# A change to a kernel

A Trainium2 kernel in Tile. Each change is traced through the code before it is run; then its result is given, and at the end why.

## The inputs

From the reference program:

~~~python
D_MODEL = 1024
BATCH = 1
SEQ = 512
DEPTH = 2
HEAD_DIM = 64
ATTN_GROUPS = ((128, 1), (512, 4), (2048, 16))
N_GROUPS = len(ATTN_GROUPS)
HEADS_PER_GROUP = 6
N_ATTN_HEADS = N_GROUPS * HEADS_PER_GROUP
ATTN_WIDTH = N_ATTN_HEADS * HEAD_DIM
ATTN_OUT_WIDTH = HEADS_PER_GROUP * HEAD_DIM
NUM_BUCKETS = 32
MAX_DISTANCE = 2048
RET_HEADS = 4
RET_QK_DIM = 256
RET_V_DIM = 2 * RET_QK_DIM
RET_QK_WIDTH = RET_HEADS * RET_QK_DIM
RET_V_WIDTH = RET_HEADS * RET_V_DIM
RET_CHUNK = 128
ROPE_BASE = 10000.0
D_FF = -(-8 * D_MODEL // (3 * 256)) * 256
ALPHA = (2 * DEPTH) ** 0.25
BETA = (8 * DEPTH) ** -0.25
LN_EPS = 1e-5
GN_EPS = 1e-5
SPLIT_SIZES = (ATTN_WIDTH, ATTN_WIDTH, ATTN_WIDTH,
               RET_QK_WIDTH, RET_QK_WIDTH, RET_V_WIDTH, RET_V_WIDTH,
               D_MODEL, D_MODEL)
IN_COLS = sum(SPLIT_SIZES)
SPLIT_POINTS = tuple(int(v) for v in np.cumsum(SPLIT_SIZES)[:-1])
kernel_name = "hybrid_dilated_attn_retention_deepnorm"
def setup_inputs(seed: int = 0) -> dict:
    key = jax.random.key(seed)
    ks = jax.random.split(key, 14)
    f32 = jnp.float32
    def nrm(k, shape, scale):
        return jax.random.normal(k, shape, f32) * scale
    return {
        "x": nrm(ks[0], (BATCH, SEQ, D_MODEL), 1.0),
        "rel_bias": nrm(ks[1], (NUM_BUCKETS, N_ATTN_HEADS), 0.2),
        "w_in": nrm(ks[2], (DEPTH, D_MODEL, IN_COLS), D_MODEL ** -0.5),
        "b_in": nrm(ks[3], (DEPTH, IN_COLS), 0.02),
        "w_attn_proj": nrm(ks[4], (DEPTH, ATTN_OUT_WIDTH, D_MODEL), BETA * ATTN_OUT_WIDTH ** -0.5),
        "w_ret_proj": nrm(ks[5], (DEPTH, RET_V_WIDTH, D_MODEL), BETA * RET_V_WIDTH ** -0.5),
        "w_out": nrm(ks[6], (DEPTH, D_MODEL, D_MODEL), BETA * D_MODEL ** -0.5),
        "ln1_g": 1.0 + nrm(ks[7], (DEPTH, D_MODEL), 0.02),
        "ln1_b": nrm(ks[8], (DEPTH, D_MODEL), 0.02),
        "w_ffn_gate": nrm(ks[9], (DEPTH, D_MODEL, D_FF), D_MODEL ** -0.5),
        "w_ffn_up": nrm(ks[10], (DEPTH, D_MODEL, D_FF), D_MODEL ** -0.5),
        "w_ffn_down": nrm(ks[11], (DEPTH, D_FF, D_MODEL), BETA * D_FF ** -0.5),
        "ln2_g": 1.0 + nrm(ks[12], (DEPTH, D_MODEL), 0.02),
        "ln2_b": nrm(ks[13], (DEPTH, D_MODEL), 0.02),
    }
def setup_inputs(seed=0):
    import zlib
    import numpy as np
    out = dict(_drawn_inputs(seed))
    spreads = {}
    factors = {'rel_bias': 8.0, 'b_in': 8.0}
    for name, (base, spread) in spreads.items():
        noise = np.random.default_rng([zlib.crc32(name.encode()), seed]).standard_normal(out[name].shape)
        drawn = base * np.exp(spread * noise) if base else spread * noise
        out[name] = __import__('jax').numpy.asarray(drawn.astype(out[name].dtype))
    for name, factor in factors.items():
        out[name] = (out[name] * factor).astype(out[name].dtype)
    return out
~~~

## The kernel

This version passes the check below.

~~~python
import math
from collections import deque
from contextlib import ExitStack
import numpy as np
import concourse.bass as bass
import concourse.tile as tile
from concourse import mybir
from concourse._compat import with_exitstack
F32 = mybir.dt.float32
F32R = mybir.dt.float32r
AF = mybir.ActivationFunctionType
ALU = mybir.AluOpType
PSUM = bass.MemoryType.PSUM
DRAM = bass.MemoryType.DRAM
P = 128
S = 512
D = 1024
KD = D // P
NI = S // P
DEPTH = 2
HD = 64
HPG = 6
NG = 3
GW = HPG * HD
AW = NG * GW
NB = 32
MAXD = 2048
RH = 4
RQ = 256
RV = 512
FF = 2816
COLS = 11648
C_QA, C_KA, C_VA = 0, AW, 2 * AW
C_QR = 3 * AW
C_KR = C_QR + RH * RQ
C_VR = C_KR + RH * RQ
C_GR = C_VR + RH * RV
C_GA = C_GR + RH * RV
C_GB = C_GA + D
ALPHA = (2 * DEPTH) ** 0.25
EPS = 1e-5
NEG = -1e30
L0, L1 = 383, 255
FPARTS = ((0, 6), (6, 14), (14, 22))
@with_exitstack
def hybrid_kernel(ctx, tc, x, rel_bias, w_in, b_in, w_attn_proj, w_ret_proj, w_out,
                  ln1_g, ln1_b, w_ffn_gate, w_ffn_up, w_ffn_down, ln2_g, ln2_b,
                  c_cos, c_sin, c_dec, c_hot, c_id, out):
    nc = tc.nc
    pe, act, dve, pool = nc.tensor, nc.scalar, nc.vector, nc.gpsimd
    keep = ctx.enter_context(tc.tile_pool(name="keep", bufs=1))
    rawp = ctx.enter_context(tc.tile_pool(name="rawp", bufs=3))
    wp = ctx.enter_context(tc.tile_pool(name="wp", bufs=5))
    opp = ctx.enter_context(tc.tile_pool(name="opp", bufs=12))
    wk = ctx.enter_context(tc.tile_pool(name="wk", bufs=4))
    sm = ctx.enter_context(tc.tile_pool(name="sm", bufs=4))
    bcp = ctx.enter_context(tc.tile_pool(name="bcp", bufs=2))
    drp = ctx.enter_context(tc.tile_pool(name="drp", bufs=1, space=DRAM))
    psm = ctx.enter_context(tc.tile_pool(name="psm", bufs=5, space=PSUM))
    psx = ctx.enter_context(tc.tile_pool(name="psx", bufs=3, space=PSUM))
    ident = keep.tile([P, P], F32, name="ident")
    cos = keep.tile([P, S], F32, name="cos")
    sin = keep.tile([P, S], F32, name="sin")
    mhalf = keep.tile([P, 1], F32, name="mhalf")
    xh = keep.tile([P, KD, S], F32R, name="xh")
    xl = keep.tile([P, KD, S], F32R, name="xl")
    yaT = keep.tile([P, NG, S], F32, name="yaT")
    dve.memset(mhalf, -0.5)
    def mm(ps, a, b, start, stop):
        pe.matmul(ps, lhsT=a, rhs=b, start=start, stop=stop)
    def mm3(ps, ah, al, bh, bl, start, stop):
        mm(ps, ah, bh, start, False)
        mm(ps, ah, bl, False, False)
        mm(ps, al, bh, False, stop)
    def psum_m():
        return psm.tile([P, S], F32, tag="mm", name="ps")
    def psum_x():
        return psx.tile([P, S], F32, tag="aux", name="px")
    def hilo(src, hi, lo):
        act.copy(out=hi, in_=src)
        dve.tensor_tensor(out=lo, in0=src, in1=hi.bitcast(F32), op=ALU.subtract)
    def raw_load(src, a, b):
        r = rawp.tile([P, 2048], F32, tag="raw", name="raw")
        v = r[:, : a * b].rearrange("p (a b) -> p a b", a=a)
        nc.sync.dma_start(v, src)
        return v
    def unit(v):
        a, b = v.shape[1], v.shape[2]
        h = wp.tile([P, 1024], F32R, tag="whi", name="whi")
        l = wp.tile([P, 1024], F32R, tag="wlo", name="wlo")
        h = h[:, : a * b].rearrange("p (a b) -> p a b", a=a)
        l = l[:, : a * b].rearrange("p (a b) -> p a b", a=a)
        hilo(v, h, l)
        return h, l
    def rows(w):
        return w.rearrange("(k p) c -> p k c", p=P)
    def slot(name="op"):
        return opp.tile([P, 2, S], F32R, tag="op", name=name)
    def bcast(src, n):
        b = bcp.tile([P, S], F32, tag="bc", name="bc")
        pool.dma_start(b[:, :n], src.partition_broadcast(P))
        return b[:, :n]
    def rstd_of(var):
        ve = sm.tile([P, 1], F32, tag="ve", name="ve")
        y = sm.tile([P, 1], F32, tag="ry", name="ry")
        t = sm.tile([P, 1], F32, tag="rt", name="rt")
        dve.tensor_scalar(ve, var, EPS, None, op0=ALU.add)
        pool.tensor_tensor(out=y, in0=ve, in1=mhalf, op=ALU.pow)
        dve.scalar_tensor_tensor(out=t, in0=y, scalar=ve, in1=y, op0=ALU.mult, op1=ALU.mult)
        dve.tensor_scalar(t, t, -0.5, 1.5, op0=ALU.mult, op1=ALU.add)
        dve.tensor_tensor(out=y, in0=y, in1=t, op=ALU.mult)
        return y
    def to_xT(src, i):
        def one(hf):
            px = psum_x()
            for d in range(4):
                pe.transpose(px[:, d * P:(d + 1) * P], src[:, (4 * hf + d) * P:(4 * hf + d + 1) * P], ident)
            pv = px.rearrange("p (d t) -> p d t", d=4)
            hilo(pv, xh[:, 4 * hf:4 * hf + 4, i * P:(i + 1) * P], xl[:, 4 * hf:4 * hf + 4, i * P:(i + 1) * P])
        return [lambda hf=hf: one(hf) for hf in range(2)]
    side, rate, credit = deque(), [1.0], [0.0]
    def tick():
        if side:
            credit[0] += rate[0]
            while side and credit[0] >= 1.0:
                credit[0] -= 1.0
                side.popleft()()
    def pace(ticks):
        rate[0], credit[0] = len(side) / ticks, 0.0
    def drain():
        while side:
            side.popleft()()
    def nothing():
        pass
    def wstat(u, cols, halves=False):
        ps = psum_m()
        h, l = u
        for k in range(KD):
            mm3(ps, h[:, k, cols], l[:, k, cols], xh[:, k], xl[:, k], k == 0, k == KD - 1)
            tick()
        return ps
    def wstat_halves(us):
        pss = [psum_m() for _ in us]
        for t in range(2):
            ts_ = slice(t * 256, (t + 1) * 256)
            for (h, l), ps in zip(us, pss):
                for k in range(KD):
                    mm3(ps[:, ts_], h[:, k], l[:, k], xh[:, k, ts_], xl[:, k, ts_], k == 0, k == KD - 1)
                    tick()
        return pss
    def xstat(units, n, st, evict, token_outer=False):
        ks = [(u, kk) for u in units for kk in range(u[0].shape[1])]
        nk = len(ks)
        def one(ps, j, i):
            (h, l), kk = ks[j]
            sh, sl = st(j, i)
            mm(ps, sh, h[:, kk], j == 0, False)
            mm(ps, sh, l[:, kk], False, False)
            mm(ps, sl, h[:, kk], False, j == nk - 1)
            tick()
        if token_outer:
            for i in range(NI):
                ps = psum_m()[:, :n]
                for j in range(nk):
                    one(ps, j, i)
                evict(i, ps)
        else:
            pss = [psum_m()[:, :n] for _ in range(NI)]
            for j in range(nk):
                for i in range(NI):
                    one(pss[i], j, i)
                    if j == nk - 1:
                        evict(i, pss[i])
    def x_tok(k, i):
        return xh[:, k, i * P:(i + 1) * P], xl[:, k, i * P:(i + 1) * P]
    def x_res(k, r):
        return xh[:, k, r::4], xl[:, k, r::4]
    nc.sync.dma_start(ident, c_id)
    with tc.tile_pool(name="init", bufs=1) as ip:
        xt = ip.tile([P, NI, D], F32, name="xt")
        for i in range(NI):
            nc.sync.dma_start(xt[:, i], x[i * P:(i + 1) * P])
        pool.dma_start(cos, c_cos)
        pool.dma_start(sin, c_sin)
        for i in range(NI):
            for f in to_xT(xt[:, i], i):
                f()
        hot = ip.tile([NB + 1, L0 + 2 * L1], F32, name="hot")
        tab = ip.tile([NB + 1, NG * HPG], F32, name="tab")
        bv = ip.tile([HPG, L0 + 2 * L1], F32, name="bv")
        pool.dma_start(hot, c_hot)
        dve.memset(tab[NB:NB + 1], NEG)
        pool.dma_start(tab[:NB], rel_bias)
        bias_d = drp.tile([HPG, L0 + 2 * L1], F32, name="bias_d")
        for g, (o, n) in enumerate(((0, L0), (L0, L1), (L0 + L1, L1))):
            px = psum_x()
            mm(px[:HPG, :n], tab[:, g * HPG:(g + 1) * HPG], hot[:, o:o + n], True, True)
            dve.tensor_copy(bv[:, o:o + n], px[:HPG, :n])
        pool.dma_start(bias_d, bv)
        bias_r = drp.tile([P, HPG * (L0 + 2 * L1)], F32, name="bias_r")
        pool.dma_start(bias_r, bias_d.rearrange("h n -> (h n)").partition_broadcast(P))
    spill = drp.tile([S, D], F32, name="spill")
    bflat = bias_r[:]
    def toeplitz(h, off, n):
        return bass.AP(tensor=bflat.tensor, offset=bflat.offset + h * (L0 + 2 * L1) + off + P - 1,
                       ap=[[HPG * (L0 + 2 * L1) - 1, P], [1, n]])
    def quarter_units(w, c0, n):
        units = []
        for kq in range(2):
            r = raw_load(w[:, 4 * kq:4 * kq + 4, c0:c0 + n], 4, n)
            units += [unit(r[:, 0:2]), unit(r[:, 2:4])]
        return units
    def attention_pair(hp, qk, v, yp, aw, bias):
        h0 = 2 * hp
        y = yp.tile([P, 2, NI, P], F32, tag="y", name="y", bufs=2)
        nm = sm.tile([P, 2, NI, 2], F32, tag="nm", name="nm", bufs=2)
        ls = sm.tile([P, 2, NI, 2], F32, tag="ls", name="ls", bufs=2)
        work = {}
        def scores(i, od, hh):
            pr, tk = slice(hh * HD, (hh + 1) * HD), slice(i * P, (i + 1) * P)
            px = psum_x()
            j0 = 1 if od == 0 and i == 0 else 0
            n0 = j0 * P
            if od == 0:
                mm(px[:, n0:2 * P], qk[0][pr, 0, tk], qk[0][pr, 1, (i - 1 + j0) * P:(i + 1) * P], True, True)
            else:
                for j in range(2):
                    mm(px[:, j * P:(j + 1) * P], qk[1 + j][pr, 0, tk], qk[1 + j][pr, 1, tk], True, True)
            s = aw.tile([P, 2 * P], F32, tag="s", name="s")
            m_, l_ = nm[:, od, i, hh:hh + 1], ls[:, od, i, hh:hh + 1]
            dve.tensor_tensor_reduce(out=s[:, n0:], in0=px[:, n0:2 * P], in1=bias[hh][:, od, n0:],
                                     scale=-1.0, scalar=3e38, op0=ALU.add, op1=ALU.min, accum_out=m_)
            act.activation(out=s[:, n0:], in_=s[:, n0:], func=AF.Exp, bias=m_, scale=-1.0, accum_out=l_)
            work[i, od, hh] = (px, s, j0)
        def turn(i, od, hh):
            px, s, j0 = work[i, od, hh]
            for j in range(j0, 2):
                pe.transpose(px[:, (2 + j) * P:(3 + j) * P], s[:, j * P:(j + 1) * P], ident)
            sT = aw.tile([P, 2 * P], F32, tag="sT", name="sT")
            act.copy(out=sT[:, j0 * P:], in_=px[:, (2 + j0) * P:])
            work[i, od, hh] = (px, sT, j0)
        def values(i, od, hh):
            px, sT, j0 = work.pop((i, od, hh))
            cs = slice((h0 + hh) * HD, (h0 + hh + 1) * HD)
            vs = (v[0][:, i - 1, cs] if i else None, v[0][:, i, cs]) if od == 0 else (v[1][:, i, cs], v[2][:, i, cs])
            for j in range(j0, 2):
                mm(px[:, :HD], sT[:, j * P:(j + 1) * P], vs[j], j == j0, j == 1)
            dve.tensor_copy(y[:, od, i, hh * HD:(hh + 1) * HD], px[:, :HD])
        fa = sm.tile([P, 2, NI, 2], F32, tag="fa", name="fa", bufs=2)
        def weigh():
            exd = drp.tile([S, 4], F32, tag="exd", name="exd", bufs=2)
            exd2 = drp.tile([S, 2], F32, tag="exd2", name="exd2", bufs=2)
            pk = sm.tile([P, NI, 4], F32, tag="pk", name="pk", bufs=2)
            pool.tensor_copy(pk[:, :, 0:2], nm[:, 1])
            pool.tensor_copy(pk[:, :, 2:4], ls[:, 1])
            pool.dma_start(exd.rearrange("(l r) c -> l r c", r=4), pk)
            qb = sm.tile([P, NI, 4], F32, tag="qb", name="qb", bufs=2)
            pool.dma_start(qb, exd.rearrange("(i p) c -> p i c", p=P))
            mn = sm.tile([P, NI, 2], F32, tag="mn", name="mn", bufs=2)
            ea = sm.tile([P, 2, NI, 2], F32, tag="ea", name="ea", bufs=2)
            wa = sm.tile([P, NI, 2], F32, tag="wa", name="wa", bufs=2)
            wb = sm.tile([P, NI, 2], F32, tag="wb", name="wb", bufs=2)
            ma, mb = nm[:, 0], qb[:, :, 0:2]
            dve.tensor_tensor(out=mn, in0=ma, in1=mb, op=ALU.min)
            dve.tensor_tensor(out=ea[:, 0], in0=mn, in1=ma, op=ALU.subtract)
            dve.tensor_tensor(out=ea[:, 1], in0=mn, in1=mb, op=ALU.subtract)
            act.activation(out=ea, in_=ea, func=AF.Exp)
            dve.tensor_tensor(out=wa, in0=ea[:, 0], in1=ls[:, 0], op=ALU.mult)
            dve.tensor_tensor(out=wb, in0=ea[:, 1], in1=qb[:, :, 2:4], op=ALU.mult)
            dve.tensor_tensor(out=wa, in0=wa, in1=wb, op=ALU.add)
            dve.reciprocal(out=wa, in_=wa)
            dve.tensor_tensor(out=wb, in0=ea[:, 1], in1=wa, op=ALU.mult)
            pool.dma_start(exd2.rearrange("(i p) c -> p i c", p=P), wb)
            pool.dma_start(fa[:, 1], exd2.rearrange("(l r) c -> l r c", r=4))
            dve.tensor_tensor(out=fa[:, 0], in0=ea[:, 0], in1=wa, op=ALU.mult)
        def scale(od):
            yv = y[:, od].rearrange("p i (h e) -> p i h e", h=2)
            pool.tensor_tensor(out=yv, in0=yv, in1=fa[:, od].unsqueeze(3).to_broadcast([P, NI, 2, HD]), op=ALU.mult)
        def place(od):
            px = psum_x()
            for i in range(NI):
                pe.transpose(px[:, i * P:(i + 1) * P], y[:, od, i], ident)
            if od == 0:
                act.copy(out=yaT[:, hp], in_=px)
            else:
                yr = yaT[:, hp].rearrange("p (l r) -> p r l", r=4)
                dve.tensor_tensor(out=yr, in0=yr, in1=px.rearrange("p (r l) -> p r l", r=4), op=ALU.add)
        blocks = [(i, od, hh) for i in range(NI) for od in range(2) for hh in range(2)]
        ops = []
        for t in range(len(blocks) + 2):
            for lag, f in ((2, values), (1, turn), (0, scores)):
                if 0 <= t - lag < len(blocks):
                    ops.append(lambda f=f, b=blocks[t - lag]: f(*b))
        ops.append(weigh)
        tail = [lambda: (scale(0), scale(1)), nothing, nothing, lambda: place(0), nothing, lambda: place(1)]
        return ops, tail
    for ly in range(DEPTH):
        w_l = rows(w_in[ly])
        b_l = b_in[ly]
        bT = sm.tile([P, COLS // P], F32, tag="bT", name="bT", bufs=2)
        braw = sm.tile([COLS // P, P], F32, tag="braw", name="braw", bufs=1)
        pool.dma_start(braw, b_l.rearrange("(a b) -> a b", b=P))
        def bias_cols(bT=bT, braw=braw):
            px = psum_x()
            pe.transpose(px[:, :COLS // P], braw, ident[:COLS // P, :COLS // P])
            dve.tensor_copy(bT, px[:, :COLS // P])
        side.append(bias_cols)
        def bcol(c):
            return bT[:, c // P:c // P + 1]
        heads = [{} for _ in range(RH)]
        def rotary(h):
            rot = []
            for c0 in (C_QR + h * RQ, C_KR + h * RQ):
                r = raw_load(w_l[:, :, c0:c0 + RQ], KD, RQ)
                prod = []
                for t in range(2):
                    ps = wstat(unit(r[:, :, t * P:(t + 1) * P]), slice(0, P))
                    pr = []
                    for tb in (cos, sin):
                        m = wk.tile([P, S], F32, tag="w2", name="rp")
                        dve.scalar_tensor_tensor(out=m, in0=ps, scalar=bcol(c0 + t * P), in1=tb, op0=ALU.add, op1=ALU.mult)
                        pr.append(m)
                    prod.append(pr)
                (t1c, t1s), (t2c, t2s) = prod
                pool.tensor_tensor(out=t1c, in0=t1c, in1=t2s, op=ALU.subtract)
                pool.tensor_tensor(out=t1s, in0=t1s, in1=t2c, op=ALU.add)
                pair = []
                for src in (t1c, t1s):
                    o_ = slot("rot")
                    hilo(src, o_[:, 0], o_[:, 1])
                    pair.append(o_)
                rot.append(pair)
            heads[h]["q"], heads[h]["k"] = rot
        def ret_values(h):
            c0 = C_VR + h * RV
            bb = bcast(b_l[c0:c0 + RV], RV)
            vr = [slot("vr") for _ in range(NI)]
            def ev(i, ps):
                t = wk.tile([P, S], F32, tag="w2", name="vt")
                dve.tensor_tensor(out=t, in0=ps, in1=bb, op=ALU.add)
                hilo(t, vr[i][:, 0], vr[i][:, 1])
            xstat(quarter_units(w_l, c0, RV), RV, x_tok, ev)
            heads[h]["v"] = vr
        with tc.tile_pool(name="attn", bufs=1) as ap_, tc.tile_pool(name="attw", bufs=3) as aw:
            v = []
            for g in range(NG):
                c0 = C_VA + g * GW
                vg = ap_.tile([P, NI, GW], F32, name=f"v{g}")
                bb = bcast(b_l[c0:c0 + GW], GW)
                def ev(i, ps, vg=vg, bb=bb):
                    dve.tensor_tensor(out=vg[:, i], in0=ps, in1=bb, op=ALU.add)
                xstat(quarter_units(w_l, c0, GW), GW, x_tok if g == 0 else x_res, ev, token_outer=(g == 0))
                if g == 0:
                    drain()
                v.append(vg)
            tail = []
            for hp in range(HPG // 2):
                bias = []
                for hh in range(2):
                    h = 2 * hp + hh
                    b = aw.tile([P, 2, 2 * P], F32, tag="bias", name="bias")
                    pool.dma_start(b[:, 0], toeplitz(h, 0, 2 * P))
                    pool.dma_start(b[:, 1, :P], toeplitz(h, L0, P))
                    pool.dma_start(b[:, 1, P:], toeplitz(h, L0 + L1, P))
                    bias.append(b)
                qk = []
                pace(2 * NG * KD)
                for g in range(NG):
                    c = g * GW + hp * P
                    r = rawp.tile([P, 2048], F32, tag="raw", name="raw")
                    r = r.rearrange("p (k q c) -> p k q c", k=KD, q=2)
                    nc.sync.dma_start(r[:, :, 0], w_l[:, :, C_QA + c:C_QA + c + P])
                    nc.sync.dma_start(r[:, :, 1], w_l[:, :, C_KA + c:C_KA + c + P])
                    t = opp.tile([P, 2, S], F32, tag="op", name="qk")
                    for j in range(2):
                        cc = (C_QA, C_KA)[j] + c
                        ps = wstat(unit(r[:, :, j]), slice(0, P))
                        o_, i_ = t[:, j], ps
                        if g:
                            o_ = o_.rearrange("p (r l) -> p r l", r=4)
                            i_ = i_.rearrange("p (l r) -> p r l", r=4)
                        dve.tensor_scalar(o_, i_, bcol(cc), (HD ** -0.5, 1.0)[j], op0=ALU.add, op1=ALU.mult)
                    qk.append(t)
                drain()
                ops, t_ = attention_pair(hp, qk, v, ap_, aw, bias)
                side.extend(ops[:16] + tail + ops[16:])
                tail = t_
            side.extend([nothing] * 14 + tail)
            pace(4 * KD + KD * NI)
            rotary(0)
            ret_values(0)
            drain()
        with tc.tile_pool(name="ret", bufs=1) as rp:
            acc = rp.tile([P, KD, S], F32, name="acc")
            wr_l = rows(w_ret_proj[ly])
            def ret_scores(h):
                dec = rp.tile([P, S], F32, tag="dec", name="dec", bufs=2)
                pool.dma_start(dec, c_dec[h])
                pa, pb, pc = slot("pa"), slot("pb"), slot("pc")
                spots = ((pa, 0), (pb, 0), (pc, 0), (pb, 384))
                heads[h]["p"] = spots
                def one(j):
                    n = S - j * P
                    ps = psum_x()[:, :n]
                    for d in range(2):
                        k_, q_ = heads[h]["k"][d], heads[h]["q"][d]
                        mm3(ps, k_[:, 0, j * P:(j + 1) * P], k_[:, 1, j * P:(j + 1) * P],
                            q_[:, 0, j * P:], q_[:, 1, j * P:], d == 0, d == 1)
                    t = wk.tile([P, S], F32, tag="w2", name="pt")
                    dve.tensor_tensor(out=t[:, :n], in0=ps, in1=dec[:, :n], op=ALU.mult)
                    sl, o = spots[j]
                    hilo(t[:, :n], sl[:, 0, o:o + n], sl[:, 1, o:o + n])
                return [lambda j=j: one(j) for j in range(NI)]
            def ret_outputs(h):
                ys = [rp.tile([P, RV], F32, tag="yb", name="yb", bufs=4) for _ in range(NI)]
                heads[h]["y"] = ys
                def one(i):
                    po = psum_x()
                    for j in range(i + 1):
                        sl, o = heads[h]["p"][j]
                        o += (i - j) * P
                        vr = heads[h]["v"][j]
                        mm3(po, sl[:, 0, o:o + P], sl[:, 1, o:o + P], vr[:, 0], vr[:, 1], j == 0, j == i)
                    st = sm.tile([P, 6], F32, tag="st", name="st")
                    mv = sm.tile([P, 2], F32, tag="mv", name="mv")
                    dve.bn_stats(out=st, in_=po)
                    dve.bn_aggr(out=mv, in_=st)
                    rs = rstd_of(mv[:, 1:2])
                    dve.tensor_scalar(ys[i], po, mv[:, 0:1], rs, op0=ALU.subtract, op1=ALU.mult)
                return [lambda i=i: one(i) for i in range(NI)]
            def ret_gates(h):
                c0 = C_GR + h * RV
                bb = bcast(b_l[c0:c0 + RV], RV)
                gs = [rp.tile([P, RV], F32, tag="gs", name="gs", bufs=4) for _ in range(NI)]
                def ev(i, ps):
                    dve.tensor_tensor(out=gs[i], in0=ps, in1=bb, op=ALU.add)
                    act.activation(out=gs[i], in_=gs[i], func=AF.Silu)
                xstat(quarter_units(w_l, c0, RV), RV, x_tok, ev)
                heads[h]["g"] = gs
            def ret_turn(h):
                ys, gs = heads[h]["y"], heads[h]["g"]
                for i in range(NI):
                    pool.tensor_tensor(out=ys[i], in0=ys[i], in1=gs[i], op=ALU.mult)
                yt = heads[h]["yt"] = []
                def one(t):
                    px = psum_x()
                    for i in range(NI):
                        pe.transpose(px[:, i * P:(i + 1) * P], ys[i][:, t * P:(t + 1) * P], ident)
                    o_ = slot("yt")
                    hilo(px, o_[:, 0], o_[:, 1])
                    yt.append(o_)
                return [lambda t=t: one(t) for t in range(NI)]
            def ret_proj_unit(h, d2):
                r = raw_load(wr_l[:, 4 * h:4 * h + 4, d2 * 512:(d2 + 1) * 512], 4, 512)
                return [unit(r[:, :, q * 256:(q + 1) * 256]) for q in range(2)]
            def ret_proj(h, u, e):
                ps = psum_m()
                cs = slice(e * P, (e + 1) * P)
                yt = heads[h]["yt"]
                for t in range(NI):
                    mm3(ps, u[0][:, t, cs], u[1][:, t, cs], yt[t][:, 0], yt[t][:, 1], t == 0, t == NI - 1)
                    tick()
                return ps
            def ret_proj_all(h):
                for d2 in range(2):
                    for q, u in enumerate(ret_proj_unit(h, d2)):
                        for e in range(2):
                            d = 4 * d2 + 2 * q + e
                            ps = ret_proj(h, u, e)
                            if h == 0:
                                act.copy(out=acc[:, d], in_=ps)
                            else:
                                dve.tensor_tensor(out=acc[:, d], in0=acc[:, d], in1=ps, op=ALU.add)
            for h in range(RH):
                if h:
                    side.extend([nothing] * 8 + ret_turn(h - 1))
                    pace(4 * KD)
                    rotary(h)
                    drain()
                    side.extend([nothing] * 2)
                    ops = ret_scores(h)
                    ret_proj_all(h - 1)
                    side.extend(ops)
                    pace(KD * NI)
                    ret_values(h)
                    drain()
                    side.extend(ret_outputs(h))
                else:
                    side.extend(ret_scores(h) + [nothing] * 2 + ret_outputs(h))
                pace(KD * NI)
                ret_gates(h)
                drain()
            side.extend([nothing] * 8 + ret_turn(RH - 1))
            ya = []
            for t in range(NG):
                o_ = slot("ya")
                hilo(yaT[:, t], o_[:, 0], o_[:, 1])
                ya.append(o_)
            wa_l = rows(w_attn_proj[ly])
            mg = []
            pace(4 * KD)
            for dp in range(KD // 2):
                ra = raw_load(w_l[:, :, C_GA + dp * 256:C_GA + (dp + 1) * 256], KD, 256)
                rb = raw_load(w_l[:, :, C_GB + dp * 256:C_GB + (dp + 1) * 256], KD, 256)
                sg = []
                for r, c in ((ra, C_GA), (rb, C_GB)):
                    for e in range(2):
                        ps = wstat(unit(r[:, :, e * P:(e + 1) * P]), slice(0, P))
                        t = wk.tile([P, S], F32, tag="w2", name="sg")
                        act.activation(out=t, in_=ps, func=AF.Sigmoid, bias=bcol(c + (2 * dp + e) * P))
                        sg.append(t)
                drain()
                ua = unit(raw_load(wa_l[:, :, dp * 256:(dp + 1) * 256], NG, 256))
                ur = unit(raw_load(wr_l[:, 4 * RH - 4:, dp * 256:(dp + 1) * 256], 4, 256))
                for e in range(2):
                    d = 2 * dp + e
                    cs = slice(e * P, (e + 1) * P)
                    ps = psum_m()
                    for t in range(NG):
                        mm3(ps, ua[0][:, t, cs], ua[1][:, t, cs], ya[t][:, 0], ya[t][:, 1], t == 0, t == NG - 1)
                    sa, sb = sg[e], sg[2 + e]
                    dve.tensor_tensor(out=sa, in0=sa, in1=ps, op=ALU.mult)
                    ps = ret_proj(RH - 1, ur, e)
                    dve.tensor_tensor(out=acc[:, d], in0=acc[:, d], in1=ps, op=ALU.add)
                    pool.tensor_tensor(out=sb, in0=sb, in1=acc[:, d], op=ALU.mult)
                    dve.tensor_tensor(out=sa, in0=sa, in1=sb, op=ALU.add)
                    o_ = slot("mg")
                    hilo(sa, o_[:, 0], o_[:, 1])
                    mg.append(o_)
        with tc.tile_pool(name="fin", bufs=1) as fp:
            xt = fp.tile([P, NI, D], F32, name="xtok")
            res = x if ly == 0 else spill
            pool.dma_start(xt, res.rearrange("(i p) d -> p i d", p=P))
            stats = [fp.tile([P, 2, 6], F32, tag=f"stats{i}", name="stats") for i in range(NI)]
            def ln_par(gsrc, bsrc):
                g_ = fp.tile([P, D], F32, tag="lng", name="lng")
                b_ = fp.tile([P, D], F32, tag="lnb", name="lnb")
                pool.dma_start(g_, gsrc.partition_broadcast(P))
                pool.dma_start(b_, bsrc.partition_broadcast(P))
                return g_, b_
            def norm(i, g_, b_):
                xi = xt[:, i]
                mv = sm.tile([P, 2], F32, tag="mv", name="mv")
                dve.bn_aggr(out=mv, in_=stats[i])
                rs = rstd_of(mv[:, 1:2])
                dve.scalar_tensor_tensor(out=xi, in0=xi, scalar=mv[:, 0:1], in1=g_, op0=ALU.subtract, op1=ALU.mult)
                dve.scalar_tensor_tensor(out=xi, in0=xi, scalar=rs, in1=b_, op0=ALU.mult, op1=ALU.add)
            def residual(i, hf, ps, first, last):
                o_ = xt[:, i, hf * 512:(hf + 1) * 512]
                if first:
                    dve.scalar_tensor_tensor(out=o_, in0=o_, scalar=ALPHA, in1=ps, op0=ALU.mult, op1=ALU.add)
                else:
                    dve.tensor_tensor(out=o_, in0=o_, in1=ps, op=ALU.add)
                if last:
                    dve.bn_stats(out=stats[i][:, hf], in_=o_)
            g_, b_ = ln_par(ln1_g[ly], ln1_b[ly])
            wo_l = rows(w_out[ly])
            def m_tok(k, i):
                return mg[k][:, 0, i * P:(i + 1) * P], mg[k][:, 1, i * P:(i + 1) * P]
            rate[0], credit[0] = 0.5, 0.0
            for hf in range(2):
                def evo(i, ps, hf=hf):
                    residual(i, hf, ps, True, True)
                    if hf == 1:
                        norm(i, g_, b_)
                        if i == 0:
                            side.extend([nothing] * 5)
                        side.extend([nothing] * 2 + to_xT(xt[:, i], i))
                xstat(quarter_units(wo_l, hf * 512, 512), 512, m_tok, evo, token_outer=(hf == 1))
            g2, b2 = ln_par(ln2_g[ly], ln2_b[ly])
            wg_l, wu_l, wd_l = rows(w_ffn_gate[ly]), rows(w_ffn_up[ly]), rows(w_ffn_down[ly])
            for part, (f0, f1) in enumerate(FPARTS):
                ht = []
                for fpair in range(f0 // 2, f1 // 2):
                    rg = raw_load(wg_l[:, :, fpair * 256:(fpair + 1) * 256], KD, 256)
                    ru = raw_load(wu_l[:, :, fpair * 256:(fpair + 1) * 256], KD, 256)
                    early = None
                    if fpair == 0:
                        early = wstat_halves([unit(r[:, :, e * P:(e + 1) * P]) for e in range(2) for r in (rg, ru)])
                    for e in range(2):
                        cs = slice(e * P, (e + 1) * P)
                        pg = early[2 * e] if early else wstat(unit(rg[:, :, cs]), slice(0, P))
                        t = wk.tile([P, S], F32, tag="w2", name="sl")
                        act.activation(out=t, in_=pg, func=AF.Silu)
                        pu = early[2 * e + 1] if early else wstat(unit(ru[:, :, cs]), slice(0, P))
                        dve.tensor_tensor(out=t, in0=t, in1=pu, op=ALU.mult)
                        o_ = slot("ht")
                        hilo(t, o_[:, 0], o_[:, 1])
                        ht.append(o_)
                    drain()
                def h_tok(k, i, ht=ht):
                    return ht[k][:, 0, i * P:(i + 1) * P], ht[k][:, 1, i * P:(i + 1) * P]
                last = part == len(FPARTS) - 1
                rate[0], credit[0] = 0.5, 0.0
                for hf in range(2):
                    units = []
                    for a in range(f0, f1, 4):
                        n = min(4, f1 - a)
                        r = raw_load(wd_l[:, a:a + n, hf * 512:(hf + 1) * 512], n, 512)
                        units += [unit(r[:, q:q + 2]) for q in range(0, n, 2)]
                    def evd(i, ps, hf=hf, part=part, last=last):
                        residual(i, hf, ps, part == 0, last)
                        if last and hf == 1:
                            norm(i, g2, b2)
                            if ly == DEPTH - 1:
                                nc.sync.dma_start(out[i * P:(i + 1) * P], xt[:, i])
                            else:
                                pool.dma_start(spill[i * P:(i + 1) * P], xt[:, i])
                                if i == 0:
                                    side.extend([nothing] * 5)
                                side.extend([nothing] * 2 + to_xT(xt[:, i], i))
                    xstat(units, 512, h_tok, evd, token_outer=(last and hf == 1))
def _bucket(dist):
    me = NB // 2
    large = me + (np.log(np.maximum(dist, me) / me) / np.log(MAXD / me) * (NB - me)).astype(np.int32)
    return np.where(dist < me, dist, np.minimum(large, NB - 1)).astype(np.int32)
def _constants():
    half = RQ // 2
    pos = np.arange(S, dtype=np.float32)
    inv = np.float32(10000.0) ** (-np.arange(half, dtype=np.float32) / np.float32(half))
    ang = (inv[:, None] * pos[None]).astype(np.float32)
    n = np.arange(S)[None, :] - np.arange(P)[:, None]
    dec = np.zeros((RH, P, S), np.float32)
    for h in range(RH):
        lg = math.log(1.0 - 2.0 ** (-5.0 - h))
        dec[h] = np.where(n >= 0, np.exp(lg * np.maximum(n, 0)), 0.0) * RQ ** -0.5
    hot = np.zeros((NB + 1, L0 + 2 * L1), np.float32)
    i0 = np.arange(L0)
    rel0 = 255 - i0
    b0 = np.where((rel0 >= 0) & (rel0 <= 128), _bucket(np.clip(rel0, 0, 128)), NB)
    i1 = np.arange(L1)
    rel1 = 127 - i1
    bk = _bucket(np.maximum(rel1, 0) * 4)
    b1 = np.where(rel1 >= 0, bk, NB)
    b2 = np.where((rel1 >= 0) & (rel1 % 4 == 0), bk, NB)
    hot[b0, i0] = 1.0
    hot[b1, L0 + i1] = 1.0
    hot[b2, L0 + L1 + i1] = 1.0
    return {"cos": np.cos(ang).astype(np.float32), "sin": np.sin(ang).astype(np.float32), "dec": dec,
            "hot": hot, "id": np.eye(P, dtype=np.float32)}
_INS = ["x", "rel_bias", "w_in", "b_in", "w_attn_proj", "w_ret_proj", "w_out", "ln1_g", "ln1_b",
        "w_ffn_gate", "w_ffn_up", "w_ffn_down", "ln2_g", "ln2_b"]
def kernel(**inputs):
    import concourse.bacc as bacc
    from concourse.bass_utils import run_bass_kernel_spmd
    nc = bacc.Bacc("TRN2", target_bir_lowering=False, num_devices=1)
    arrays, args = {}, []
    for name in _INS:
        a = np.ascontiguousarray(inputs[name])
        if name == "x":
            a = a.reshape(S, D)
        arrays[f"in_{name}"] = a
    for name, a in _constants().items():
        arrays[f"const_{name}"] = np.ascontiguousarray(a)
    for name, a in arrays.items():
        args.append(nc.dram_tensor(name, a.shape, mybir.dt.from_np(a.dtype), kind="ExternalInput").ap())
    args.append(nc.dram_tensor("out", (S, D), F32, kind="ExternalOutput").ap())
    with tile.TileContext(nc) as tc:
        hybrid_kernel(tc, *args)
    r = run_bass_kernel_spmd(nc, [arrays], core_ids=[0])
    return r.results[0]["out"].reshape(1, S, D)
~~~

## The check

Each version is built for the chip and then run in the instruction-level simulator with its race detector on. The run must end, and the outputs must be finite and agree with the reference within bounds. A version can fail by a data race, a semaphore race, a deadlock, NaN or inf, wrong values, a read of memory that it has not written, or a refusal by the build. The simulator fills memory that was never written with NaN and refuses most reads of bytes that still belong to an earlier tile. Tile gives a tile its slot at its first write; tiles of one tag take their slots in the order in which the code first writes them, while other ready work may be reordered; a deadlock over slots is found when the kernel is built.

## Change 1, to the kernel above

~~~diff
--- before.py
+++ after.py
@@ -52,12 +52,12 @@
     rawp = ctx.enter_context(tc.tile_pool(name="rawp", bufs=3))
     wp = ctx.enter_context(tc.tile_pool(name="wp", bufs=5))
     opp = ctx.enter_context(tc.tile_pool(name="opp", bufs=12))
-    wk = ctx.enter_context(tc.tile_pool(name="wk", bufs=4))
+    wk = ctx.enter_context(tc.tile_pool(name="wk", bufs=7))
     sm = ctx.enter_context(tc.tile_pool(name="sm", bufs=4))
     bcp = ctx.enter_context(tc.tile_pool(name="bcp", bufs=2))
     drp = ctx.enter_context(tc.tile_pool(name="drp", bufs=1, space=DRAM))
-    psm = ctx.enter_context(tc.tile_pool(name="psm", bufs=5, space=PSUM))
-    psx = ctx.enter_context(tc.tile_pool(name="psx", bufs=3, space=PSUM))
+    psm = ctx.enter_context(tc.tile_pool(name="psm", bufs=4, space=PSUM))
+    psx = ctx.enter_context(tc.tile_pool(name="psx", bufs=4, space=PSUM))
     ident = keep.tile([P, P], F32, name="ident")
     cos = keep.tile([P, S], F32, name="cos")
     sin = keep.tile([P, S], F32, name="sin")
@@ -216,36 +216,42 @@
         nm = sm.tile([P, 2, NI, 2], F32, tag="nm", name="nm", bufs=2)
         ls = sm.tile([P, 2, NI, 2], F32, tag="ls", name="ls", bufs=2)
         work = {}
-        def scores(i, od, hh):
-            pr, tk = slice(hh * HD, (hh + 1) * HD), slice(i * P, (i + 1) * P)
-            px = psum_x()
+        def scores(i, od):
+            tk = slice(i * P, (i + 1) * P)
+            pxs = [psum_x() for _ in range(2)]
             j0 = 1 if od == 0 and i == 0 else 0
-            n0 = j0 * P
+            prs = [slice(hh * HD, (hh + 1) * HD) for hh in range(2)]
             if od == 0:
-                mm(px[:, n0:2 * P], qk[0][pr, 0, tk], qk[0][pr, 1, (i - 1 + j0) * P:(i + 1) * P], True, True)
+                for px, pr in zip(pxs, prs):
+                    mm(px[:, j0 * P:2 * P], qk[0][pr, 0, tk], qk[0][pr, 1, (i - 1 + j0) * P:(i + 1) * P], True, True)
             else:
                 for j in range(2):
-                    mm(px[:, j * P:(j + 1) * P], qk[1 + j][pr, 0, tk], qk[1 + j][pr, 1, tk], True, True)
-            s = aw.tile([P, 2 * P], F32, tag="s", name="s")
-            m_, l_ = nm[:, od, i, hh:hh + 1], ls[:, od, i, hh:hh + 1]
-            dve.tensor_tensor_reduce(out=s[:, n0:], in0=px[:, n0:2 * P], in1=bias[hh][:, od, n0:],
-                                     scale=-1.0, scalar=3e38, op0=ALU.add, op1=ALU.min, accum_out=m_)
-            act.activation(out=s[:, n0:], in_=s[:, n0:], func=AF.Exp, bias=m_, scale=-1.0, accum_out=l_)
-            work[i, od, hh] = (px, s, j0)
-        def turn(i, od, hh):
-            px, s, j0 = work[i, od, hh]
-            for j in range(j0, 2):
-                pe.transpose(px[:, (2 + j) * P:(3 + j) * P], s[:, j * P:(j + 1) * P], ident)
-            sT = aw.tile([P, 2 * P], F32, tag="sT", name="sT")
-            act.copy(out=sT[:, j0 * P:], in_=px[:, (2 + j0) * P:])
-            work[i, od, hh] = (px, sT, j0)
-        def values(i, od, hh):
-            px, sT, j0 = work.pop((i, od, hh))
-            cs = slice((h0 + hh) * HD, (h0 + hh + 1) * HD)
-            vs = (v[0][:, i - 1, cs] if i else None, v[0][:, i, cs]) if od == 0 else (v[1][:, i, cs], v[2][:, i, cs])
-            for j in range(j0, 2):
-                mm(px[:, :HD], sT[:, j * P:(j + 1) * P], vs[j], j == j0, j == 1)
-            dve.tensor_copy(y[:, od, i, hh * HD:(hh + 1) * HD], px[:, :HD])
+                    for px, pr in zip(pxs, prs):
+                        mm(px[:, j * P:(j + 1) * P], qk[1 + j][pr, 0, tk], qk[1 + j][pr, 1, tk], True, True)
+            s = wk.tile([P, 2, 2 * P], F32, tag="w2", name="s")
+            n0 = j0 * P
+            for hh in range(2):
+                m_, l_ = nm[:, od, i, hh:hh + 1], ls[:, od, i, hh:hh + 1]
+                dve.tensor_tensor_reduce(out=s[:, hh, n0:], in0=pxs[hh][:, n0:2 * P], in1=bias[hh][:, od, n0:],
+                                         scale=-1.0, scalar=3e38, op0=ALU.add, op1=ALU.min, accum_out=m_)
+                act.activation(out=s[:, hh, n0:], in_=s[:, hh, n0:], func=AF.Exp, bias=m_, scale=-1.0, accum_out=l_)
+            work[i, od] = (pxs, s, j0)
+        def turn(i, od):
+            pxs, s, j0 = work[i, od]
+            sT = wk.tile([P, 2, 2 * P], F32, tag="w2", name="sT")
+            for hh, px in enumerate(pxs):
+                for j in range(j0, 2):
+                    pe.transpose(px[:, (2 + j) * P:(3 + j) * P], s[:, hh, j * P:(j + 1) * P], ident)
+                (act.copy, dve.tensor_copy)[hh](out=sT[:, hh, j0 * P:], in_=px[:, (2 + j0) * P:])
+            work[i, od] = (pxs, sT, j0)
+        def values(i, od):
+            pxs, sT, j0 = work.pop((i, od))
+            for hh, px in enumerate(pxs):
+                cs = slice((h0 + hh) * HD, (h0 + hh + 1) * HD)
+                vs = (v[0][:, i - 1, cs] if i else None, v[0][:, i, cs]) if od == 0 else (v[1][:, i, cs], v[2][:, i, cs])
+                for j in range(j0, 2):
+                    mm(px[:, :HD], sT[:, hh, j * P:(j + 1) * P], vs[j], j == j0, j == 1)
+                dve.tensor_copy(y[:, od, i, hh * HD:(hh + 1) * HD], px[:, :HD])
         fa = sm.tile([P, 2, NI, 2], F32, tag="fa", name="fa", bufs=2)
         def weigh():
             exd = drp.tile([S, 4], F32, tag="exd", name="exd", bufs=2)
@@ -285,10 +291,10 @@
             else:
                 yr = yaT[:, hp].rearrange("p (l r) -> p r l", r=4)
                 dve.tensor_tensor(out=yr, in0=yr, in1=px.rearrange("p (r l) -> p r l", r=4), op=ALU.add)
-        blocks = [(i, od, hh) for i in range(NI) for od in range(2) for hh in range(2)]
+        blocks = [(i, od) for i in range(NI) for od in range(2)]
         ops = []
-        for t in range(len(blocks) + 2):
-            for lag, f in ((2, values), (1, turn), (0, scores)):
+        for t in range(len(blocks) + 1):
+            for lag, f in ((1, turn), (0, scores), (1, values)):
                 if 0 <= t - lag < len(blocks):
                     ops.append(lambda f=f, b=blocks[t - lag]: f(*b))
         ops.append(weigh)
@@ -383,7 +389,7 @@
                     qk.append(t)
                 drain()
                 ops, t_ = attention_pair(hp, qk, v, ap_, aw, bias)
-                side.extend(ops[:16] + tail + ops[16:])
+                side.extend(ops[:10] + tail + ops[10:])
                 tail = t_
             side.extend([nothing] * 14 + tail)
             pace(4 * KD + KD * NI)
@@ -412,7 +418,7 @@
                     hilo(t[:, :n], sl[:, 0, o:o + n], sl[:, 1, o:o + n])
                 return [lambda j=j: one(j) for j in range(NI)]
             def ret_outputs(h):
-                ys = [rp.tile([P, RV], F32, tag="yb", name="yb", bufs=4) for _ in range(NI)]
+                ys = []
                 heads[h]["y"] = ys
                 def one(i):
                     po = psum_x()
@@ -426,6 +432,7 @@
                     dve.bn_stats(out=st, in_=po)
                     dve.bn_aggr(out=mv, in_=st)
                     rs = rstd_of(mv[:, 1:2])
+                    ys.append(wk.tile([P, RV], F32, tag="w2", name="yb"))
                     dve.tensor_scalar(ys[i], po, mv[:, 0:1], rs, op0=ALU.subtract, op1=ALU.mult)
                 return [lambda i=i: one(i) for i in range(NI)]
             def ret_gates(h):
~~~

### Trace

1. The diff, hunk by hunk.
- Pools: `wk` goes from 4 to 7 buffers (tag `w2`, 2048 B each); `psm` from 5 to 4 banks, `psx` from 3 to 4.
- `scores`, `turn`, `values`: one call handles both heads. It takes two `aux` banks and puts `s` and `sT` in `w2` as `[P, 2, 256]`; the second head's copy moves to VectorE.
- `blocks`: 16 become 8, and the order per trip is turn(t-1), scores(t), values(t-1).
- `side.extend`: the tail goes in after 10 ops instead of 16.
- `ret_outputs`: `ys` starts empty and each `one(i)` appends a `w2` tile; tag `yb` in `rp` is gone.

2. Space. PSUM is 4 + 4 = 8 banks. SBUF in the attention phase: `keep` 512+2048+2048+32+16384+16384+6144 = 43552; `rawp` 24576; `wp` 40960; `opp` 49152; `wk` 14336; `sm` about 2880; `bcp` 4096. Those come to 179552. `attn` holds v 18432 and y 8192, and `attw` bias 6144: 212320 in all, against about 208 KiB. That is tight, so the difference matters: `wk` grows by 3*2048 = 6144, while removed `s` and `sT` were 2*3*1024 = 6144. The attention total is unchanged. `ret` gains 6144 and loses 8192. `fin` adds about 24832 to 179552, and `init` is similar. All fit.

3. Shapes. `s[:, hh, n0:]`, `pxs[hh][:, n0:2 * P]` and `bias[hh][:, od, n0:]` are all 256 wide, or 128 when j0 = 1. A `w2` slot is 512 fp32 and `[P, 2, 256]` fills it exactly. VectorE may read PSUM and write SBUF, so the new `tensor_copy` is legal. Each instruction still has one PSUM tensor input.

4. Unwritten halves? For block (0, 0), j0 = 1: `s[:, hh, 128:]` is written, `turn` transposes j = 1 only, the copy covers `px[:, 384:]` into `sT[:, hh, 128:]`, and `values` reads j = 1 only, with start j == j0. The other 128 columns are never read.

5. PSUM banks of the paired scores. Head 0 contracts on partitions 0-63 and head 1 on 64-127, which are different row tiles issued back to back. The Trainium skill's PSUM page says different row tiles may not write one bank at once. Here `pxs = [psum_x() for _ in range(2)]` gives each head its own tile, and each tile is padded to a bank, so the interleaved pairs go to different banks. Within one bank, the two od = 1 matmuls share a row group and disjoint columns, neither accumulating later. The transposes go to columns 256 and up. The values matmul then starts its own group at columns 0-63, after the VectorE read of the scores; its clear of the bits harms no data that is still to be copied.

6. `aux` slots in attention. t = 0: scores(0) takes 2. t = 1: turn(0) takes none, scores(1) takes 2 (4 live), values(0) frees 2. A middle trip t = 4: blocks 3 and 4 hold 4, then values(3) frees 2. t = 8: turn(7), values(7). Does anything need a fifth? After op index 9, `values(2)` has run and only block 3 is open, 2 banks. Each `place` takes one and depends on earlier y data only, so it frees by itself. The total of ops is 1 + 21 + 2 + 1 = 25.

7. Order across pairs. `y`, `nm`, `ls` and `fa` have 2 buffers. Pair 0's tail runs within pair 1's ops, and a drain precedes pair 2's ops, so pair 2's first writes find pair 0's tiles finished with. `fa` of pair 1 is written in its `weigh`, beyond index 10 and after pair 0's scale.

8. `w2` during `rotary(0)`. Rotary holds up to 4 (t1c, t1s, t2c, t2s). Attention holds at most s(b-1), sT(b-1), s(b): 3. That sums to 7. Once s is written, its release needs only PE work. `op` slots then: qk 3, rot 4, vr 4 = 11 of 12.

9. `psm` with 4. `xstat` takes 4 at once and each is evicted by its own `evict`. `wstat_halves` takes 4, all consumed before another is needed. Both fit without overlap.

10. `ys` lifetime, the serious question. `ret_turn(h - 1)` is called after a drain, so the list has 4 entries and `ys[i]` is valid. The 4 tiles stay live through transposes queued in `rotary(h)`: 12 items over 32 ticks, rate 0.375, so the turns come at ticks 24, 27, 30 and 32. Rotary's q part writes its four `w2` tiles after ticks 8 and 16. 4 ys + 4 = 8 > 7. So t2s must wait for a `ys` slot, while t1c, t1s and t2c cannot be freed before t2s.

11. Is that a cycle? A `ys` tile is freed by its last transpose, in `one(3)`. Those transposes need `ys`, the Pool multiply (`gs` is ready), and `aux` banks. The hilo out of `px` writes a `yt` slot of tag `op`, which comes in code order after q's `rot` slots, and those wait on t2s. So no `px` can be evicted before t2s exists. With 3 `aux` banks the fourth turn would be stuck and the loop closed. There are 4, and the `po` banks of `ret_outputs` were freed when `ys` was written, so all four turns transpose into four banks, `ys` is released, t2s is written, then `rot`, then `yt`.

12. Does the PE reach those transposes? The k part's wstat needs `psm`: q t = 1 held, k t = 0 and k t = 1 held: 3 of 4. `whi`/`wlo` come from hilo work independent of `w2`. This needs the blocked VectorE write to be passed by other ready work, which is permitted. The passing kernel already needs the same: ya 3 + yt 4 + mg[5] is the 13th `op` slot of 12, freed only by dp = 3's matmuls.

13. The last head. sg tiles come after ticks 8, 16, 24 and 32. 4 ys + 3 sg = 7, and the fourth waits for `ys`. Its turns are all emitted by tick 32 and have 4 banks. In dp = 3, the blocked sa of d = 5 plus four new sg make 5 of 7, and the matmul banks drain through acc and sa, so `psm` 4 suffices.

14. Other `w2` users beside `ys`: `pt` of head h is written before that head's outputs, after the previous head's turns were drained. `vt` likewise. `ret_gates` uses none. `sl` in the FFN is short-lived.

15. Weighing. Every new operand is legal, the bytes fit, and dependencies are between tracked tiles. The riskiest access is t2s's slot in `rotary(h)`, closed by `psx` with `bufs=4`, exactly enough for the four turns. The remaining risk is a slot deadlock there should the builder order work less freely. A pass is forecast.

Verdict before the run: it passes the check (chance of passing: 80 in 100).

### Result

The version passed the check.

## Why change 1 passed

A near version failed with a data race:

~~~text
PsumBankConflict: PSUM bank conflict (core 0): PE WRITE(px_800) and the earlier PE WRITE(px_800) both use PSUM bank 4, partitions 0-31, and nothing orders them: the earlier instruction is PE instruction #475 and engine PE is only synchronized with PE instructions through #396. PSUM collision: two Tensor Engine matmuls from different row tiles (stationary operands at SBUF partitions 0 and 64, tiling mode 64x128) write the same PSUM bank quadrant (partitions 0-127 and 0-127) without ordering. The PE array runs different row tiles of one tiling mode concurrently; on trn2 this is NRT error 1004 (PSUM_COLLISION) at 4 or more fp32 columns per matmul and silently wrong sums at 1-2 columns.
[cut]
~~~

From that version to this one (the hunks that bear on the fault; 2 others are left out):

~~~diff
--- before.py
+++ after.py
@@ -220,42 +219,38 @@
         def scores(i, od):
             tk = slice(i * P, (i + 1) * P)
-            px = psum_x()
+            pxs = [psum_x() for _ in range(2)]
             j0 = 1 if od == 0 and i == 0 else 0
             prs = [slice(hh * HD, (hh + 1) * HD) for hh in range(2)]
             if od == 0:
-                for hh, pr in enumerate(prs):
-                    mm(px[:, (2 * hh + j0) * P:(2 * hh + 2) * P], qk[0][pr, 0, tk],
-                       qk[0][pr, 1, (i - 1 + j0) * P:(i + 1) * P], True, True)
+                for px, pr in zip(pxs, prs):
+                    mm(px[:, j0 * P:2 * P], qk[0][pr, 0, tk], qk[0][pr, 1, (i - 1 + j0) * P:(i + 1) * P], True, True)
             else:
                 for j in range(2):
-                    for hh, pr in enumerate(prs):
-                        mm(px[:, (2 * hh + j) * P:(2 * hh + j + 1) * P], qk[1 + j][pr, 0, tk], qk[1 + j][pr, 1, tk], True, True)
+                    for px, pr in zip(pxs, prs):
+                        mm(px[:, j * P:(j + 1) * P], qk[1 + j][pr, 0, tk], qk[1 + j][pr, 1, tk], True, True)
             s = wk.tile([P, 2, 2 * P], F32, tag="w2", name="s")
-            pv = px.rearrange("p (h k) -> p h k", h=2)
             n0 = j0 * P
             for hh in range(2):
                 m_, l_ = nm[:, od, i, hh:hh + 1], ls[:, od, i, hh:hh + 1]
-                dve.tensor_tensor_reduce(out=s[:, hh, n0:], in0=pv[:, hh, n0:], in1=bias[hh][:, od, n0:],
+                dve.tensor_tensor_reduce(out=s[:, hh, n0:], in0=pxs[hh][:, n0:2 * P], in1=bias[hh][:, od, n0:],
                                          scale=-1.0, scalar=3e38, op0=ALU.add, op1=ALU.min, accum_out=m_)
                 act.activation(out=s[:, hh, n0:], in_=s[:, hh, n0:], func=AF.Exp, bias=m_, scale=-1.0, accum_out=l_)
-            work[i, od] = (s, j0)
+            work[i, od] = (pxs, s, j0)
         def turn(i, od):
-            s, j0 = work[i, od]
-            px = psum_x()
-            pv = px.rearrange("p (h k) -> p h k", h=2)
-            for hh in range(2):
+            pxs, s, j0 = work[i, od]
+            sT = wk.tile([P, 2, 2 * P], F32, tag="w2", name="sT")
+            for hh, px in enumerate(pxs):
                 for j in range(j0, 2):
-                    pe.transpose(pv[:, hh, j * P:(j + 1) * P], s[:, hh, j * P:(j + 1) * P], ident)
-            sT = wk.tile([P, 2, 2 * P], F32, tag="w2", name="sT")
-            act.copy(out=sT[:, :, j0 * P:], in_=pv[:, :, j0 * P:])
-            work[i, od] = (px, sT, j0)
+                    pe.transpose(px[:, (2 + j) * P:(3 + j) * P], s[:, hh, j * P:(j + 1) * P], ident)
+                (act.copy, dve.tensor_copy)[hh](out=sT[:, hh, j0 * P:], in_=px[:, (2 + j0) * P:])
+            work[i, od] = (pxs, sT, j0)
         def values(i, od):
-            px, sT, j0 = work.pop((i, od))
-            for hh in range(2):
+            pxs, sT, j0 = work.pop((i, od))
+            for hh, px in enumerate(pxs):
                 cs = slice((h0 + hh) * HD, (h0 + hh + 1) * HD)
                 vs = (v[0][:, i - 1, cs] if i else None, v[0][:, i, cs]) if od == 0 else (v[1][:, i, cs], v[2][:, i, cs])
                 for j in range(j0, 2):
-                    mm(px[:, hh * HD:(hh + 1) * HD], sT[:, hh, j * P:(j + 1) * P], vs[j], j == j0, j == 1)
-            dve.tensor_copy(y[:, od, i], px[:, :P])
+                    mm(px[:, :HD], sT[:, hh, j * P:(j + 1) * P], vs[j], j == j0, j == 1)
+                dve.tensor_copy(y[:, od, i, hh * HD:(hh + 1) * HD], px[:, :HD])
         fa = sm.tile([P, 2, NI, 2], F32, tag="fa", name="fa", bufs=2)
         def weigh():
~~~

The easiest place to break is the paired `scores`. Head 0's operands start at partition 0 and head 1's at 64, so their matmuls are different row tiles, issued back to back. The skill's PSUM page says that different row tiles cannot access one bank at once and that software must order them. The message states the same rule.

Here `pxs = [psum_x() for _ in range(2)]` gives each head a tile, and two live PSUM tiles never share a bank. In `for px, pr in zip(pxs, prs)` the adjacent 64-row matmuls of the two heads therefore write different banks. In one bank, both od = 1 matmuls use the same row tile. The transposes that follow there need `s`, which VectorE makes by reading those scores, so they are ordered behind them.

The near version had one `px = psum_x()` and wrote head `hh` at `(2 * hh + j0) * P` or `(2 * hh + j) * P`. Disjoint columns do not help, since the rule goes by bank and quadrant. Its message names two PE writes to `px_800`, stationary operands at partitions 0 and 64, mode 64x128. That fits these lines. Only instruction #475 is identified, so which `od` branch it was is not shown.

On a chip. No chip run of this version is shown, and a pass in the simulator leaves that open.

The trace in hindsight. The forecast was right, and step 5 decided it.

Step 10 is false: "t1c, t1s and t2c cannot be freed before t2s". `pool.tensor_tensor(out=t1s, in0=t1s, in1=t2c, op=ALU.add)` does not read t2s and is t2c's last reader, so t2c can be freed if this ready add is scheduled first.

Step 11 builds on it: "the loop closed" with 3 banks does not follow. Step 15's "exactly enough for the four turns" falls with it.

The byte total 212320, the 25 ops and the turn ticks 24, 27, 30, 32 recount correctly. The pass settles that the build finds a slot order; which order it chose is not shown, so steps 11 and 12 rested partly on a guess.

To carry over. When matmuls of two heads that start at different SBUF partitions are put side by side, check that each row tile writes its own PSUM tile; disjoint columns of one bank are not enough.
